# A change to a kernel

A Trainium2 kernel in raw Bass. Each change is traced through the code before it is run; then its result is given, and at the end why.

## The inputs

From the reference program:

~~~python
D_MODEL = 1024
BATCH = 1
SEQ = 256
DEPTH = 2
CHUNK = 64
N_PREV_CHUNKS = 8
BAND = CHUNK * (N_PREV_CHUNKS + 1)
MAX_REL = 128
HEAD_DIM = 64
MIX_WIDTH = D_MODEL
D_SB = MIX_WIDTH // 2
D_CA = MIX_WIDTH - D_SB
H_SB = D_SB // HEAD_DIM
H_CA = D_CA // HEAD_DIM
SB_QBLOCK = 128
D_FF = int(round(8 * D_MODEL / 3 / 256)) * 256
FFN_RESIDUAL = 0.5
ALPHA = (2 * DEPTH) ** 0.25
BETA_INIT = (8 * DEPTH) ** -0.25
LN_EPS = 1e-5
RMS_EPS = 1e-6
kernel_name = "hybrid_stickbreak_chunkattn_macaron_deepnorm"
_drawn_inputs = setup_inputs
def setup_inputs(seed: int = 0) -> dict:
    key = jax.random.key(seed)
    ks = jax.random.split(key, 32)
    f32 = jnp.float32
    L, D, F = DEPTH, D_MODEL, D_FF
    std_d = D ** -0.5
    std_f = F ** -0.5
    def nrm(k, shape, std):
        return jax.random.normal(k, shape, f32) * std
    def gain(k, shape):
        return 1.0 + 0.02 * jax.random.normal(k, shape, f32)
    x = jax.random.normal(ks[0], (BATCH, SEQ, D), f32)
    w_in = jnp.concatenate([
        nrm(ks[1], (L, D, D_SB), std_d),
        nrm(ks[2], (L, D, D_SB), std_d),
        nrm(ks[3], (L, D, D_SB), std_d * BETA_INIT),
        nrm(ks[4], (L, D, D_CA), std_d),
        nrm(ks[5], (L, D, D_CA), std_d),
        nrm(ks[6], (L, D, D_CA), std_d * BETA_INIT),
    ], axis=-1)
    return {
        "x": x,
        "ffn1_w_gate": nrm(ks[7], (L, D, F), std_d),
        "ffn1_w_up": nrm(ks[8], (L, D, F), std_d),
        "ffn1_w_down": nrm(ks[9], (L, F, D), std_f * BETA_INIT),
        "ln1_g": gain(ks[10], (L, D)),
        "ln1_b": 0.02 * jax.random.normal(ks[11], (L, D), f32),
        "w_in": w_in,
        "rel_bias": 0.1 * jax.random.normal(ks[12], (L, H_CA, 2 * MAX_REL + 1), f32),
        "sb_out_g": gain(ks[13], (L, D_SB)),
        "ca_out_g": gain(ks[14], (L, D_CA)),
        "w_out": nrm(ks[15], (L, MIX_WIDTH, D), MIX_WIDTH ** -0.5 * BETA_INIT),
        "ln2_g": gain(ks[16], (L, D)),
        "ln2_b": 0.02 * jax.random.normal(ks[17], (L, D), f32),
        "ffn2_w_gate": nrm(ks[18], (L, D, F), std_d),
        "ffn2_w_up": nrm(ks[19], (L, D, F), std_d),
        "ffn2_w_down": nrm(ks[20], (L, F, D), std_f * BETA_INIT),
        "ln3_g": gain(ks[21], (L, D)),
        "ln3_b": 0.02 * jax.random.normal(ks[22], (L, D), f32),
    }
def setup_inputs(seed=0):
    import zlib
    import numpy as np
    out = dict(_drawn_inputs(seed))
    spreads = {}
    factors = {}
    for name, (base, spread) in spreads.items():
        noise = np.random.default_rng([zlib.crc32(name.encode()), seed]).standard_normal(out[name].shape)
        drawn = base * np.exp(spread * noise) if base else spread * noise
        out[name] = __import__('jax').numpy.asarray(drawn.astype(out[name].dtype))
    for name, factor in factors.items():
        out[name] = (out[name] * factor).astype(out[name].dtype)
    return out
~~~

## The kernel

This version passes the check below. Parts that the changes do not touch are left out, as marked.

~~~python
from contextlib import ExitStack
import numpy as np
import concourse.bass as bass
from concourse import mybir
ALU = mybir.AluOpType
ACT = mybir.ActivationFunctionType
F32 = mybir.dt.float32
F32R = mybir.dt.float32r
AX_X = mybir.AxisListType.X
P = 128
D = 1024
T = 256
# ... lines 13 to 20 left out
UW = 2048
# ... lines 22 to 26 left out
FFN_UNITS = 3 * FP
WIN_UNITS = 12
WOUT_UNITS = 4
UNITS = 2 * FFN_UNITS + WIN_UNITS + WOUT_UNITS
SLOT_AT = (UW, 2 * UW, 0, 3 * UW)
def at(slot, c=slice(0, UW)):
    return slice(SLOT_AT[slot] + c.start, SLOT_AT[slot] + c.stop)
# ... lines 34 to 38 left out
FFN_BASE = (0, FFN_UNITS + WIN_UNITS + WOUT_UNITS)
# ... lines 40 to 43 left out
    seen, before = [0, 0, 0], []
# ... lines 45 to 67 left out
def trunk(nc, x_in, first_in, stream, ln_gb, mix_g, rel_band, out):
    ctx = ExitStack()
    with ctx:
# ... lines 71 to 76 left out
        raw = sb("raw", [P, 3, UW])
        w_hi = sb("w_hi", [P, 4 * UW], F32R)
        w_lo = sb("w_lo", [P, 4 * UW], F32R)
# ... lines 80 to 122 left out
        S = [bank[6], bank[7]]
# ... lines 124 to 128 left out
        hi_ready = sem("hi_ready")
        next_first_hi = sem("next_first_hi")
        lo_ready = sem("lo_ready")
# ... lines 132 to 138 left out
        first_hi = sem("first_hi")
        first_lo = sem("first_lo")
# ... lines 141 to 218 left out
        def used(l, rel):
            return l * UNITS + (rel + 4)
        def split(l, rel):
            return l * UNITS + (rel + 4)
# ... lines 223 to 232 left out
        def phase(l, p):
            return l * 3 + p
# ... lines 235 to 238 left out
        HALVES = [slice(0, UW // 2), slice(UW // 2, UW)]
        CHUNKS = ((0, 1), (1, 2), (2, 3), (3, 4), (4, 6), (6, 8))
# ... lines 241 to 250 left out
        FIRST_LO = 2 * len(CHUNKS)
# ... lines 252 to 255 left out
        def _(sp):
            def load(slot, n, back=3):
                sp.wait_ge(lo_ready, n + (4 - back))
                fetch(slot, n)
            def fetch(slot, n):
                if slot == 0:
                    for c, ready in zip(HALVES, (half_ready, raw_ready[0])):
                        sp.dma_start(raw[:, 0, c], stream[n][:, c]).then_inc(ready, 16)
                else:
                    sp.dma_start(raw[:, slot, :], stream[n]).then_inc(raw_ready[slot], 16)
            def ffn_loads(l, f):
                first = l * UNITS + FFN_BASE[f]
# ... lines 268 to 282 left out
                    sp.wait_ge(wsum_done, 3 * seven_step(l, f, j + 1) + 3)
                    fetch(1, first + 3 * j + 10)
                load(0, first + 3 * SF + 3)
                load(2, first + FFN_UNITS - 1)
            for q, (k0, k1) in enumerate(CHUNKS):
                sp.dma_start(chunk[q], first_in[:, 768 * k0:768 * k1]).then_inc(chunk_ready[q], 16)
            for c, ready in zip(HALVES, (g1_half_ready, raw_ready[2])):
                sp.dma_start(raw[:, 2, c], stream[2][:, c]).then_inc(ready, 16)
            sp.sem_inc(lo_ready, 5)
            with sp.Fori(0, DEPTH) as l:
                ffn_loads(l, 0)
                with sp.Fori(0, WIN_UNITS // 3) as i:
                    for s in range(3):
                        load(s, l * UNITS + ATT0 + i * 3 + s)
                for a in range(WOUT_UNITS):
                    rel = ATT0 + WIN_UNITS + a
                    load(SLOT[rel], l * UNITS + rel, back=2 if a == 0 else 3)
                for s in range(3):
                    load(s, l * UNITS + FFN_BASE[1] + s, back=2 if s == 1 else 3)
                ffn_loads(l, 1)
                for s in range(3):
                    load(s, l * UNITS + UNITS + s)
            for tb in range(2):
                for half in range(2):
                    cols = slice(512 * half, 512 * half + 512)
                    sp.wait_ge(xn_done, 4 * (3 * DEPTH) + (2 * tb + half + 1))
                    sp.dma_start(out[tb * P:(tb + 1) * P, cols], xn[:, tb, cols]).then_inc(stored, 16)
            sp.wait_ge(stored, 64)
        @block.gpsimd
        def _(pool):
            nc.gpsimd.memset(ident, 0.0).then_inc(consts, 1)
            nc.gpsimd.memset(neg_tri, -1.0).then_inc(consts, 1)
            nc.gpsimd.memset(neg_one, -1.0).then_inc(consts, 1)
            nc.gpsimd.memset(eps[:, 0:1], LN_EPS).then_inc(consts, 1)
            nc.gpsimd.memset(eps[:, 1:2], RMS_EPS).then_inc(consts, 1)
            nc.gpsimd.memset(head_mean, 0.0).then_inc(consts, 1)
            pool.wait_ge(consts, 6)
            nc.gpsimd.affine_select(out=ident, in_=ident, compare_op=ALU.not_equal, fill=1.0,
                                    base=0, pattern=[[-1, P]], channel_multiplier=1).then_inc(consts, 1)
            nc.gpsimd.affine_select(out=neg_tri, in_=neg_tri, compare_op=ALU.is_ge, fill=0.0,
                                    base=0, pattern=[[-1, P]], channel_multiplier=1).then_inc(consts, 1)
            pool.wait_ge(consts, 8)
            nc.gpsimd.memset(head_mean[0:HD, 0:HD], 1.0 / HD).then_inc(consts, 1)
            pool.wait_ge(consts, 9)
            nc.gpsimd.memset(head_mean[HD:P, HD:P], 1.0 / HD).then_inc(consts, 1)
            def load_lnp(l, p):
                pool.wait_ge(xn_done, phase(l, p) * 4 + 4)
                pool.dma_start(lnp[:, :, :], ln_gb[phase(l, p)].partition_broadcast(P)).then_inc(lnp_ready, 16)
            def wait_alone(semaphore, value):
                pool.wait_ge(semaphore, value)
                pool.sem_inc(pool_steps, 1)
            def causal(tiles, b, done):
                view = sb_view(tiles, b)[:, :, 0:P]
                nc.gpsimd.affine_select(out=view, in_=view, compare_op=ALU.is_gt, fill=0.0, base=0,
                                        pattern=[[0, len(SB_BANKS[b][1])], [1, P]],
                                        channel_multiplier=-1).then_inc(done, 1)
            pool.wait_ge(raw_ready[1], 64)
            pool.dma_start(xn[:, :, :], x_in.rearrange("(b p) d -> p b d", p=P)).then_inc(x_loaded, 16)
            pool.wait_ge(x_loaded, 16)
            pool.sem_inc(xn_done, 4)
            for l in range(DEPTH):
                wait_alone(lo_ready, split(l, 15))
                load_lnp(l, 0)
                pool.dma_start(mixg[:, :], mix_g[l]).then_inc(att_par, 16)
                pool.dma_start(band[:, :, :], rel_band[l]).then_inc(att_par, 16)
                wait_alone(att_par, (l + 1) * 32)
                nc.gpsimd.tensor_scalar(mixg[:, :], mixg[:, :], -0.5, None, ALU.mult).then_inc(gain_ready, 1)
                nc.gpsimd.memset(band[0:64, :, 192:256], NEG).then_inc(band_ready, 1)
                load_lnp(l, 1)
                for b in range(7):
                    if b < 6:
                        wait_alone(sp_done, l * 6 + (b + 1))
                        causal(stick_t, b, spm_done)
# ... lines 356 to 361 stand in the diff
            nc.scalar.preload_act_table(ACT.Silu)
            act.sem_inc(unit_used, 3)
            def split_hi(l, rel, slot, filled, into=None, after=None):
                act.wait_ge(raw_ready[slot], loaded(l, slot, filled))
                if slot == 0:
                    act.wait_ge(half_ready, loaded(l, slot, filled))
                act.wait_ge(unit_used, used(l, rel - 3 if after is None else after))
                nc.scalar.activation(w_hi[:, at(slot if into is None else into)], raw[:, slot, :],
                                     ACT.Copy).then_inc(hi_ready, 1)
            def split_pure_hi():
                nc.scalar.activation(w_hi[:, at(1, seven(0, 3))], raw[:, 1, 512:2048], ACT.Copy).then_inc(hi_part, 1)
            def split_differences_hi(l, f, j):
                act.wait_ge(wsum_done, 3 * seven_step(l, f, j) + 1)
                nc.scalar.activation(w_hi[:, at(1, seven(3, 2))], wsum[:, 0:1024], ACT.Copy).then_inc(hi_part, 1)
            def split_last_parts_hi(l, f, j):
                act.wait_ge(wsum_done, 3 * seven_step(l, f, j) + 3)
                nc.scalar.activation(w_hi[:, at(1, seven(5, 2))], wsum[:, 1024:2048], ACT.Copy).then_inc(hi_ready, 1)
            def split_second_hi(l, filled, after, into):
                act.wait_ge(raw_ready[1], loaded(l, 1, filled))
                act.wait_ge(unit_used, used(l, after))
                for c, done in zip(HALVES, (first_hi, hi_ready)):
                    nc.scalar.activation(w_hi[:, at(into, c)], raw[:, 1, c], ACT.Copy).then_inc(done, 1)
            def w_in_hi(l, a):
                split_hi(l, ATT0 + a, SLOT[ATT0 + a], FILLED[ATT0 + a], into=W_IN_AT[a],
                         after=ATT0 + (1 if a == 4 else a - 4))
            def w_out_hi(l, i):
                rel = ATT0 + WIN_UNITS + i
                split_hi(l, rel, SLOT[rel], FILLED[rel], into=W_OUT_AT[i], after=ATT0 + (9, 9, 11, 11)[i])
            def x_hi(count, g):
                tb, half = divmod(g, 2)
                act.wait_ge(xt_done, (count - 1) * 4 + (g + 1))
                nc.scalar.activation(xT_hi[:, 4 * half:4 * half + 4, tb * P:(tb + 1) * P],
                                     bank[g][:, :].rearrange("p (c t) -> p c t", c=4),
                                     ACT.Copy).then_inc(xhi_done, 1)
            def rstd(l, p, tb):
                n = phase(l, p) * 2 + tb
                act.wait_ge(ln_step, n * LN_STEPS + LN_MEAN)
                nc.scalar.activation(flat(scratch), xn[:, tb, :], ACT.Square, bias=sums[:, tb, 2:3],
                                     accum_out=sums[:, tb, 3:4]).then_inc(var_done, 1)
                act.wait_ge(var_done, n + 1)
                nc.scalar.activation(lt[:, tb, 0:1], sums[:, tb, 3:4], ACT.Ln, scale=1.0 / D,
                                     bias=eps[:, 0:1]).then_inc(lnv_done, 1)
                act.wait_ge(lnv_done, n + 1)
                nc.scalar.activation(lt[:, tb, 1:2], lt[:, tb, 0:1], ACT.Exp, scale=-0.5).then_inc(rstd_done, 1)
            def after_ln(l, p):
                count = phase(l, p + 1)
                rstd(l, p, 0)
                if count == 3 * DEPTH:
                    rstd(l, p, 1)
                    return
                x_hi(count, 0)
                x_hi(count, 1)
                rstd(l, p, 1)
                if p > 0:
                    nc.scalar.preload_act_table(ACT.Silu)
                x_hi(count, 2)
                x_hi(count, 3)
            def ffn(l, f):
                base = FFN_BASE[f]
                first = FILLED[base:base + 3]
                def silu(j, rel):
                    act.wait_ge(unit_used, used(l, base + rel))
                    nc.scalar.activation(sg, bank[0][:, :], ACT.Silu).then_inc(silu_done, 1)
                def silu_rows(r, tb, done):
                    act.wait_ge(*((unit_used, used(l, base + 1)) if tb else (row_done, r + 1)))
                    c = slice(tb * 256, tb * 256 + 256)
                    gate = slice(0, 256) if f else slice(256, 512)
                    nc.scalar.activation(sg[:, c], bank[4 + tb][:, gate], ACT.Silu).then_inc(done, 1)
                def high_h(j):
                    act.wait_ge(hsum_done, seven_step(l, f, j) + 1)
                    nc.scalar.activation(h_hi[:, :, :], hs[:, 1:8, :], ACT.Copy).then_inc(hhi_done, 1)
                def first_unit_hi():
                    act.wait_ge(raw_ready[1], loaded(l, 1, first[1] + 1))
                    act.wait_ge(unit_used, used(l, base + 1))
                    split_pure_hi()
                r = phase(l, 2 * f) - 1
                if r < 0:
                    for half, c in enumerate(HALVES):
                        act.wait_ge((g1_half_ready, raw_ready[2])[half], 16)
                        nc.scalar.activation(w_hi[:, at(2, c)], raw[:, 2, c],
                                             ACT.Copy).then_inc((first_hi, hi_ready)[half], 1)
                    silu(0, 0)
                    for half, c in enumerate(HALVES):
                        act.wait_ge((half_ready, raw_ready[0])[half], 16)
                        nc.scalar.activation(w_hi[:, at(0, c)], raw[:, 0, c],
                                             ACT.Copy).then_inc((first_hi, hi_ready)[half], 1)
# ... lines 448 to 531 left out
                if r < 3 * DEPTH - 2:
                    act.wait_ge(half_ready, loaded(l, 0, first[0] + FP))
                    act.wait_ge(unit_used, used(l, base + 3 * SF + 1))
                    for c, ready, done in zip(HALVES, (half_ready, raw_ready[0]), (next_first_hi, hi_ready)):
                        act.wait_ge(ready, loaded(l, 0, first[0] + FP))
                        nc.scalar.activation(w_hi[:, at(3, c)], raw[:, 0, c], ACT.Copy).then_inc(done, 1)
# ... lines 538 to 612 left out
            def attention(l):
                r = phase(l, 1) - 1
# ... lines 615 to 683 left out
                split_hi(l, FFN_BASE[1], 0, FILLED[FFN_BASE[1]], into=0, after=ATT0 + 12)
                mixed_hi(l, 1, 1)
                split_second_hi(l, FILLED[FFN_BASE[1] + 1], ATT0 + 13, 3)
            for q in range(len(CHUNKS)):
# ... lines 688 to 690 left out
                for s in range(2):
                    nc.scalar.activation(w_hi[:, at(s, w_chunk(q))], chunk_part(q, 1 + s),
                                         ACT.Copy).then_inc(hi_ready if q == len(CHUNKS) - 1 else first_hi, 1)
# ... lines 694 to 701 left out
        def _(dve):
            def split_lo(l, rel, slot):
                dve.wait_ge(hi_ready, l * UNITS + (rel + 1))
                nc.vector.tensor_tensor(w_lo[:, at(slot)], raw[:, slot, :], w_hi[:, at(slot)].bitcast(F32),
                                        ALU.subtract).then_inc(lo_ready, 1)
            def split_up_lo(l, rel, c):
                cols = slice(c * P, (c + 1) * P)
                dve.wait_ge(hi_ready, l * UNITS + (rel + 1))
                raw_c, hi_c, lo_c = (t.rearrange("p (k d) -> p k d", k=KC)[:, :, cols]
                                     for t in (raw[:, 0, :], w_hi[:, at(0)], w_lo[:, at(0)]))
                nc.vector.tensor_tensor(lo_c, raw_c, hi_c.bitcast(F32),
                                        ALU.subtract).then_inc((up_lo_first, lo_ready)[c], 1)
            def split_lo_into(l, rel, slot, into):
                dve.wait_ge(hi_ready, l * UNITS + (rel + 1))
                nc.vector.tensor_tensor(w_lo[:, at(into)], raw[:, slot, :], w_hi[:, at(into)].bitcast(F32),
                                        ALU.subtract).then_inc(lo_ready, 1)
            def weight_differences(l, f, j, filled):
                dve.wait_ge(raw_ready[1], loaded(l, 1, filled))
                dve.wait_ge(lo_ready, split(l, FFN_BASE[f] + 3 * j + 1))
                r = raw[:, 1, :].rearrange("p (s d) -> p s d", s=4)
                nc.vector.tensor_tensor(wsum[:, 0:1024].rearrange("p (s d) -> p s d", s=2),
                                        r[:, 0, :].unsqueeze(1).to_broadcast([P, 2, 512]), r[:, 1:3, :],
                                        ALU.subtract).then_inc(wsum_done, 1)
            def weight_chain(l, f, j):
                n = 3 * seven_step(l, f, j)
                dve.wait_ge(wsum_done, n + 1)
                nc.vector.tensor_tensor(wsum[:, 1024:1536], raw[:, 1, 1024:1536], wsum[:, 0:512],
                                        ALU.subtract).then_inc(wsum_done, 1)
                dve.wait_ge(wsum_done, n + 2)
                nc.vector.tensor_tensor(wsum[:, 1536:2048], raw[:, 1, 1536:2048], wsum[:, 1024:1536],
                                        ALU.subtract).then_inc(wsum_done, 1)
# ... lines 733 to 735 left out
            def split_pure_lo(l, f, j):
                c = at(1, seven(0, 3))
                dve.wait_ge(hi_part, 2 * seven_step(l, f, j) + 1)
                nc.vector.tensor_tensor(w_lo[:, c], raw[:, 1, 512:2048], w_hi[:, c].bitcast(F32),
                                        ALU.subtract).then_inc(lo_part, 1)
            def split_differences_lo(l, f, j):
                c = at(1, seven(3, 2))
                dve.wait_ge(hi_part, 2 * seven_step(l, f, j) + 2)
                nc.vector.tensor_tensor(w_lo[:, c], wsum[:, 0:1024], w_hi[:, c].bitcast(F32),
                                        ALU.subtract).then_inc(lo_part, 1)
            def split_last_parts_lo(l, rel):
                c = at(1, seven(5, 2))
                dve.wait_ge(hi_ready, l * UNITS + (rel + 1))
                nc.vector.tensor_tensor(w_lo[:, c], wsum[:, 1024:2048], w_hi[:, c].bitcast(F32),
                                        ALU.subtract).then_inc(lo_ready, 1)
            def split_half_lo(half, slot=0, into=0):
                c = HALVES[half]
                nc.vector.tensor_tensor(w_lo[:, at(into, c)], raw[:, slot, c], w_hi[:, at(into, c)].bitcast(F32),
                                        ALU.subtract).then_inc((first_lo, lo_ready)[half], 1)
            def split_second_lo(l, p, rel, into, halves=(0, 1)):
                for half in halves:
                    dve.wait_ge(*((hi_ready, l * UNITS + (rel + 1)) if half else
                                  (first_hi, phase(l, p) + FIRST_HI + 2)))
                    split_half_lo(half, 1, into)
            def w_out_lo(l, i):
                split_lo_into(l, ATT0 + WIN_UNITS + i, SLOT[ATT0 + WIN_UNITS + i], W_OUT_AT[i])
            def x_lo(count, groups):
                for g in groups:
                    tb, half = divmod(g, 2)
                    dve.wait_ge(xhi_done, (count - 1) * 4 + (g + 1))
                    part = slice(4 * half, 4 * half + 4), slice(tb * P, (tb + 1) * P)
                    nc.vector.tensor_tensor(xT_lo[:, part[0], part[1]],
                                            bank[g][:, :].rearrange("p (c t) -> p c t", c=4),
                                            xT_hi[:, part[0], part[1]].bitcast(F32),
                                            ALU.subtract).then_inc(xlo_done, 1)
            def layer_norm(l, p):
                dve.wait_ge(xn_done, phase(l, p) * 4 + 4)
                dve.wait_ge(lnp_ready, phase(l, p) * 16 + 16)
                halves = [slice(512 * half, 512 * half + 512) for half in range(2)]
                final = phase(l, p + 1) == 3 * DEPTH
                def normalised(tb, half):
                    cols = halves[half]
                    nc.vector.scalar_tensor_tensor(out=xn[:, tb, cols], in0=centred[:, tb, cols],
                                                   scalar=lt[:, tb, 4:5], in1=lnp[:, 1, cols],
                                                   op0=ALU.mult, op1=ALU.add).then_inc(xn_done, 1)
                for tb in range(2):
                    n = phase(l, p) * 2 + tb
                    k = [0]
                    def done(ins):
                        k[0] += 1
                        ins.then_inc(ln_step, 1)
                    def after(count):
                        dve.wait_ge(ln_step, n * LN_STEPS + count)
                    for half, cols in enumerate(halves):
                        if p != 1:
                            dve.wait_ge(m_read, (2 * l + p // 2) * 8 + 8)
                        dve.wait_ge(y_done, n * 2 + (half + 1))
                        done(nc.vector.scalar_tensor_tensor(out=xn[:, tb, cols], in0=xn[:, tb, cols],
                                                            scalar=ALPHA if p == 1 else 1.0,
                                                            in1=(Y if p == 1 else FFN_Y)[tb][half][:, :],
                                                            op0=ALU.mult, op1=ALU.add,
                                                            accum_out=sums[:, tb, half:half + 1]))
                        if final and tb == 1 and half == 0:
                            normalised(0, 0)
                    after(k[0])
                    minus_mean = sums[:, tb, 2:3]
                    done(nc.vector.tensor_scalar(minus_mean, sums[:, tb, 0:1], sums[:, tb, 1:2], -1.0 / D,
                                                 ALU.add, ALU.mult))
                    assert k[0] == LN_MEAN
                    after(k[0])
                    for cols in halves:
                        done(nc.vector.scalar_tensor_tensor(out=centred[:, tb, cols], in0=xn[:, tb, cols],
                                                            scalar=minus_mean, in1=lnp[:, 0, cols],
                                                            op0=ALU.add, op1=ALU.mult))
                    more = tb == 1 and not final
                    if final and tb == 1:
                        normalised(0, 1)
                    if more:
                        x_lo(phase(l, p + 1), (0,))
                    dve.wait_ge(var_done, n + 1)
                    done(nc.vector.tensor_scalar(lt[:, tb, 2:3], sums[:, tb, 3:4], -0.5 / D, -0.5 * LN_EPS,
                                                 ALU.mult, ALU.add))
                    after(k[0])
                    dve.wait_ge(rstd_done, n + 1)
                    y = lt[:, tb, 1:2]
                    done(nc.vector.tensor_scalar(lt[:, tb, 3:4], y, y, lt[:, tb, 2:3], ALU.mult, ALU.mult))
                    after(k[0])
                    done(nc.vector.tensor_scalar(lt[:, tb, 4:5], lt[:, tb, 3:4], 1.5, y, ALU.add, ALU.mult))
                    assert k[0] == LN_STEPS
                    after(k[0])
                    for half in range(2):
                        if half == 1 and more:
# ... lines 828 to 835 stand in the diff
                n = 2 * l + f
                both, three = wsum[:, 0:512], wsum[:, 512:1024]
                def add(tb, half, block, first=False, after=0):
                    cols = slice(512 * half, 512 * half + 512)
                    if after:
                        dve.wait_ge(m_read, n * 8 + after)
                    nc.vector.scalar_tensor_tensor(out=xn[:, tb, cols], in0=xn[:, tb, cols],
                                                   scalar=ALPHA if first else 1.0, in1=block,
                                                   op0=ALU.mult, op1=ALU.add).then_inc(m_read, 1)
                if part == 0:
                    dve.wait_ge(xn_done, phase(l, 2 * f) * 4 + 4)
                    dve.wait_ge(m_done, n * 4 + 1)
                    nc.vector.tensor_copy(both, M[1][:, :]).then_inc(m_read, 1)
                    add(1, 1, M[1][:, :], first=True)
                elif part == 1:
                    dve.wait_ge(m_done, n * 4 + 2)
                    add(1, 0, M[5][:, :], first=True)
                elif part == 2:
                    dve.wait_ge(m_done, n * 4 + 4)
                    nc.vector.tensor_tensor(both, both, M[6][:, :], ALU.add).then_inc(m_read, 1)
                    dve.wait_ge(m_read, n * 8 + 4)
                    nc.vector.tensor_tensor(three, both, M[7][:, :], ALU.add).then_inc(m_read, 1)
                else:
                    add(1, 0, both, after=4)
                    add(0, 1, three, first=True, after=5)
                    add(0, 0, three, first=True, after=5)
            def ffn(l, f):
                base = FFN_BASE[f]
                def gated(j, rel, source, first=False):
                    if not first:
                        dve.wait_ge(hlo_done, it(l, f, j))
                    dve.wait_ge(silu_done, it(l, f, j) + 1)
                    dve.wait_ge(unit_used, used(l, base + rel))
                    four = "p (c b t) -> p c b t"
                    nc.vector.scalar_tensor_tensor(out=h_pair, in0=sg.rearrange(four, c=2, b=2), scalar=0.5,
                                                   in1=source[:, :].rearrange(four, c=2, b=2), op0=ALU.mult,
                                                   op1=ALU.mult).then_inc(hf_done, 1)
                def up_sum(j, c):
                    dve.wait_ge(up_copied, 2 * wide(l, f, j) + c + 1)
                    nc.vector.tensor_tensor(ez[:, c, 0:T], ez[:, c, 0:T], ez[:, c, T:2 * T],
                                            ALU.add).then_inc(up_summed, 1)
                    if c == 0:
                        dve.wait_ge(hlo_done, it(l, f, j))
                        dve.wait_ge(silu_done, it(l, f, j) + 1)
                    dve.wait_ge(up_summed, 2 * ((2 * l + f) * (SF - 1) + j - 2) + c + 1)
                    two = "p (b t) -> p b t"
                    last = nc.vector.scalar_tensor_tensor(out=h_pair[:, c, :, :],
                                                          in0=sg[:, c * T:(c + 1) * T].rearrange(two, b=2), scalar=0.5,
                                                          in1=ez[:, c, 0:T].rearrange(two, b=2), op0=ALU.mult,
                                                          op1=ALU.mult)
                    if c == 1:
                        last.then_inc(hf_done, 1)
                def h_sums(j):
                    dve.wait_ge(hf_done, it(l, f, j) + 1)
                    n = 2 * seven_step(l, f, j)
                    nc.vector.tensor_tensor(hs[:, 2, :], hs[:, 6, :], hs[:, 0, :], ALU.add).then_inc(hsum_step, 1)
                    nc.vector.tensor_tensor(hs[:, 4, :], hs[:, 0, :], hs[:, 1, :], ALU.subtract)
                    dve.wait_ge(hsum_step, n + 1)
                    nc.vector.tensor_tensor(hs[:, 3, :], hs[:, 2, :], hs[:, 1, :], ALU.subtract).then_inc(hsum_step, 1)
                    dve.wait_ge(hsum_step, n + 2)
                    nc.vector.tensor_tensor(hs[:, 5, :], hs[:, 7, :], hs[:, 3, :], ALU.subtract).then_inc(hsum_done, 1)
                def low_h(j):
                    dve.wait_ge(hhi_done, it(l, f, j) + 1)
                    nc.vector.tensor_tensor(h_lo[:, :, :], hs[:, 1:8, :], h_hi[:, :, :].bitcast(F32),
                                            ALU.subtract).then_inc(hlo_done, 1)
                def gated_rows(r, tb):
                    dve.wait_ge(*((silu_done, it(l, f, 0) + 1) if tb else (row_silu, r + 1)))
                    c = slice(tb * 256, tb * 256 + 256)
                    nc.vector.scalar_tensor_tensor(out=row_out[:, c], in0=sg[:, c], scalar=0.5,
                                                   in1=bank[4 + tb][:, slice(256, 512) if f else slice(0, 256)],
                                                   op0=ALU.mult, op1=ALU.mult).then_inc(row_h_done, 1)
                r = 2 * l + f - 1
                if r < 0:
                    for half in range(2):
                        dve.wait_ge(*((hi_ready, 3) if half else (first_hi, FIRST_HI + 1)))
                        split_half_lo(half, 2, 2)
                    gated(0, 1, bank[7], first=True)
                    h_sums(0)
                    for half in range(2):
                        dve.wait_ge(*((hi_ready, 4) if half else (first_hi, FIRST_HI + 2)))
                        split_half_lo(half)
                    weight_sums(l, f, 0, FILLED[base + 1] + 1)
                    split_pure_lo(l, f, 0)
# ... lines 919 to 924 stand in the diff
                    gated_rows(r, 0)
                    gated_rows(r, 1)
                    split_lo(l, base + 3, 0)
                    h_sums(0)
                    split_pure_lo(l, f, 0)
                    split_differences_lo(l, f, 0)
                    low_h(0)
                for j in range(1):
                    split_last_parts_lo(l, base + 3 * j + 4)
                    if j == 0 and r < 0:
                        gated(j + 1, 3 * j + 3, bank[6])
                        split_lo(l, base + 3 * j + 5, 2)
                        weight_sums(l, f, j + 1, FILLED[base + 1] + 2 + j)
                    elif j == 0:
                        split_lo(l, base + 3 * j + 5, 2)
                        gated(j + 1, 3 * j + 3, bank[7])
                        weight_sums(l, f, j + 1, FILLED[base + 1] + 2 + j)
                    h_sums(j + 1)
                    split_pure_lo(l, f, j + 1)
                    if r < 0:
                        low_h(j + 1)
                        split_up_lo(l, base + 3 * j + 6, 0)
                        split_up_lo(l, base + 3 * j + 6, 1)
                        split_differences_lo(l, f, j + 1)
                    else:
                        split_differences_lo(l, f, j + 1)
                        low_h(j + 1)
                        split_up_lo(l, base + 3 * j + 6, 0)
                        split_up_lo(l, base + 3 * j + 6, 1)
                def gate_sum(j):
                    dve.wait_ge(gate_copied, 2 * wide_gate(l, f, j) + 2)
                    nc.vector.tensor_tensor(gate_sums[:, :, 0:T], gate_sums[:, :, 0:T], gate_sums[:, :, T:2 * T],
                                            ALU.add).then_inc(gate_summed, 1)
                def low_parts(j):
                    split_up_lo(l, base + 3 * j + 3, 0)
                    split_differences_lo(l, f, j)
                    split_up_lo(l, base + 3 * j + 3, 1)
                    low_h(j)
                    split_last_parts_lo(l, base + 3 * j + 4)
                    gate_sum(j)
                def next_unit(j):
                    weight_sums(l, f, j + 1, FILLED[base + 1] + 2 + j)
                    split_lo(l, base + 3 * j + 5, 2)
                    up_sum(j + 1, 0)
                    split_pure_lo(l, f, j + 1)
                    up_sum(j + 1, 1)
                    h_sums(j + 1)
                split_last_parts_lo(l, base + 7)
                next_unit(1)
                with dve.Fori(2, SF - 1) as j:
                    low_parts(j)
                    next_unit(j)
                low_parts(SF - 1)
                split_lo(l, base + 3 * SF + 2, 2)
                gather(l, f, 0)
                up_sum(SF, 0)
                gather(l, f, 1)
                up_sum(SF, 1)
                gather(l, f, 2)
                split_lo(l, base + 3 * SF + 3, 0)
                dve.wait_ge(hhi_done, it(l, f, SF) + 1)
                nc.vector.tensor_tensor(h_lo[:, 0:4, :].rearrange("p (c b) t -> p c b t", c=2), h_pair,
                                        h_hi[:, 0:4, :].bitcast(F32).rearrange("p (c b) t -> p c b t", c=2),
                                        ALU.subtract).then_inc(hlo_done, 1)
                gather(l, f, 3)
                split_lo(l, base + 3 * SF + 4, 1)
                split_lo(l, base + 3 * SF + 5, 2)
                last = 2 * l + f == 2 * DEPTH - 1
                if not last:
                    dve.wait_ge(next_first_hi, 2 * l + f + 1)
                    c = at(3, HALVES[0])
                    nc.vector.tensor_tensor(w_lo[:, c], raw[:, 0, HALVES[0]], w_hi[:, c].bitcast(F32), ALU.subtract)
                gated(FP - 1, 3 * SF + 3, M[1])
                if not last:
                    dve.wait_ge(hi_ready, l * UNITS + (base + FFN_UNITS + 1))
                    c = at(3, HALVES[1])
                    nc.vector.tensor_tensor(w_lo[:, c], raw[:, 0, HALVES[1]], w_hi[:, c].bitcast(F32),
                                            ALU.subtract).then_inc(lo_ready, 1)
                dve.wait_ge(hhi_done, it(l, f, FP - 1) + 1)
                nc.vector.tensor_tensor(hl_lo[:, :, :].rearrange("p c (b t) -> p c b t", b=2), h_pair,
                                        hl_hi[:, :, :].bitcast(F32).rearrange("p c (b t) -> p c b t", b=2),
                                        ALU.subtract).then_inc(hlo_done, 1)
                if not last:
                    split_second_lo(l, 2 * f + 1, base + FFN_UNITS + 1, 0)
# ... lines 1009 to 1015 left out
            def softplus_lo(l, b):
                heads = SB_BANKS[b][1]
                dve.wait_ge(sp_hi_done, l * 6 + (b + 1))
                nc.vector.tensor_tensor(by_head(SP_LO[SP_AT[b]], heads), sb_view(stick_t, b),
                                        by_head(SP_HI[SP_AT[b]], heads).bitcast(F32),
                                        ALU.subtract).then_inc(sp_lo_done, 1)
# ... lines 1022 to 1048 left out
            def square_lo(l, part, i):
                dve.wait_ge(sq_hi_done, l * 4 + (2 * part + i + 1))
                nc.vector.tensor_tensor(SP_LO[i], ez[:, i, :], SP_HI[i].bitcast(F32),
                                        ALU.subtract).then_inc(sq_lo_done, 1)
# ... lines 1053 to 1072 left out
            def mixed_lo(l, part, i):
                dve.wait_ge(mhi_done, l * 4 + (2 * part + i + 1))
                c = slice(4 * part + 2 * i, 4 * part + 2 * i + 2)
                nc.vector.tensor_tensor(xT_lo[:, c, :], qT[:, c, :], xT_hi[:, c, :].bitcast(F32),
                                        ALU.subtract).then_inc(mlo_done, 1)
# ... lines 1078 to 1085 left out
            def attention(l):
# ... lines 1087 to 1149 left out
                split_lo_into(l, FFN_BASE[1], 0, 0)
                split_second_lo(l, 2, FFN_BASE[1] + 1, 3, (0,))
            for q in range(len(CHUNKS)):
                k = slice(CHUNKS[q][0], CHUNKS[q][1])
                dve.wait_ge(x_chunk_hi, q + 1)
                nc.vector.tensor_tensor(xT_lo[:, k, :], x_chunk(q), xT_hi[:, k, :].bitcast(F32),
                                        ALU.subtract).then_inc(x_chunk_lo, 1)
                for s in range(2):
                    c = at(s, w_chunk(q))
                    last = q == len(CHUNKS) - 1
                    dve.wait_ge(*((hi_ready, s + 1) if last else (first_hi, 2 * q + s + 1)))
                    nc.vector.tensor_tensor(w_lo[:, c], chunk_part(q, 1 + s), w_hi[:, c].bitcast(F32),
                                            ALU.subtract).then_inc(first_lo, 1)
# ... lines 1163 to 1170 left out
        def _(pe):
# ... lines 1172 to 1175 left out
            def columns(l, rel, slot, out_bank, halves=(0, 1)):
                pe.wait_ge(lo_ready, split(l, rel))
                for c in halves:
                    for kc in range(KC):
                        w = slice(kc * 256 + c * P, kc * 256 + (c + 1) * P)
                        last = three(out_bank[:, c * T:(c + 1) * T], (w_hi[:, at(slot, w)], w_lo[:, at(slot, w)]),
# ... lines 1182 to 1185 left out
            def value_rows(l, part, tb, half):
                a = 8 + 2 * part
                if half == 0:
                    pe.wait_ge(unit_evac, l * WIN_UNITS + (a + tb - 1))
                    pe.wait_ge(lo_ready, split(l, ATT0 + a + 1))
                t = slice(tb * P, (tb + 1) * P)
                c0 = UW if part == 0 else 0
                w = [tile[:, :].rearrange("p (s c) -> p s c", s=2)[:, :, c0:c0 + UW] for tile in (w_hi, w_lo)]
# ... lines 1194 to 1200 left out
            def down(slot, hi, lo, c0, tbs, start=False, stop=False, halves=(0, 1), turn=None):
                for tb in tbs:
                    for half in halves:
                        for c in range(2):
# ... lines 1205 to 1208 left out
                            last = three(Y[tb][half][:, :], (hi[:, c0 + c, t], lo[:, c0 + c, t]),
                                         (w_hi[:, at(slot, w)], w_lo[:, at(slot, w)]),
                                         start and c == 0, stop and c == 1)
                return last
            def pair(slot, h, tb, half, stop=False, turn=None):
                for c in range(2):
# ... lines 1215 to 1217 left out
                    w = at(slot, slice(c * D + half * 512, c * D + half * 512 + 512))
                    last = three(FFN_Y[tb][half][:, :], (h[0][:, a, :], h[1][:, a, :]), (w_hi[:, w], w_lo[:, w]),
# ... lines 1220 to 1228 left out
            def row_products(l, rel, tb, count, turn=None):
                t = slice(tb * P, (tb + 1) * P)
                w = [tile[:, :].rearrange("p (s c) -> p s c", s=2)[:, :, UW:] for tile in (w_hi, w_lo)]
# ... lines 1232 to 1234 left out
                pe.wait_ge(hi_ready, l * UNITS + (rel + 2))
# ... lines 1236 to 1239 left out
                pe.wait_ge(lo_ready, split(l, rel + 1))
# ... lines 1241 to 1258 left out
            def first_three(l):
                def products(slot, into, kcs, w, x):
                    for c in range(2):
                        for kc in kcs:
                            last = plain(into[:, c * T:(c + 1) * T],
                                         w[:, at(slot, slice(kc * 256 + c * P, kc * 256 + (c + 1) * P))], x[:, kc, :],
                                         start=w is w_hi and x is xT_hi and kc == 0 and c == 0,
                                         stop=w is w_lo and kc == KC - 1)
                    return last
                def all_three(slot, into, kcs, x_lo_at, w_lo_at):
                    products(slot, into, kcs, w_hi, xT_hi)
                    if x_lo_at:
                        pe.wait_ge(x_chunk_lo, x_lo_at)
                    products(slot, into, kcs, w_hi, xT_lo)
                    pe.wait_ge(*w_lo_at)
                    return products(slot, into, kcs, w_lo, xT_hi)
                for q, (k0, k1) in enumerate(CHUNKS):
                    pe.wait_ge(x_chunk_hi, q + 1)
                    final = q == len(CHUNKS) - 1
                    for s, into in ((0, bank[0]), (1, bank[7])):
                        pe.wait_ge(*((hi_ready, s + 1) if final else (first_hi, 2 * q + s + 1)))
                        last = all_three(s, into, range(k0, k1), 0 if s else q + 1,
                                         (first_lo, 2 * q + s + 1))
# ... lines 1282 to 1284 left out
                for half in range(2):
                    pe.wait_ge(*((hi_ready, 3) if half else (first_hi, FIRST_HI + 1)))
                    last = all_three(2, bank[0], range(4 * half, 4 * half + 4), 0,
                                     (lo_ready, split(0, 2)) if half else (first_lo, FIRST_LO + 1))
# ... lines 1289 to 1294 left out
            def wide_half(o, slot, c):
                for kc in range(KC):
                    w = at(slot, slice(kc * 256 + c * P, kc * 256 + (c + 1) * P))
                    if kc % 2 == 0:
                        plain(o[:, :], w_hi[:, w], xT[:, :, kc, :], start=kc == 0)
                        last = plain(o[:, 0:T], w_lo[:, w], xT_hi[:, kc, :])
                    else:
                        plain(o[:, 0:T], w_lo[:, w], xT_hi[:, kc, :])
                        last = plain(o[:, :], w_hi[:, w], xT[:, :, kc, :], stop=kc == KC - 1)
# ... lines 1304 to 1307 left out
            def ffn(l, f, count):
                base = FFN_BASE[f]
# ... lines 1310 to 1313 left out
                def gate_half(j, c):
                    if c == 0:
                        pe.wait_ge(lo_ready, split(l, base + 3 * j + 2))
# ... lines 1317 to 1320 left out
                def up_half(j, c, first=False):
# ... lines 1322 to 1327 left out
                    else:
                        pe.wait_ge(lo_ready, split(l, base + 3 * j + 3))
                        pe.wait_ge(up_copied, 2 * wide(l, f, j + 1) + 1)
                    wide_half(bank[0], 0, c).then_inc(unit_used if c else up_first, 1)
                def product(m, start=False, signal=None, parts=(0, 1, 2)):
                    a, b = WINOGRAD[m]
                    w = at(1, seven(b))
                    h = (h_hi[:, a, :], h_hi[:, a, :], h_lo[:, a, :])
                    d = (w_hi[:, w], w_lo[:, w], w_hi[:, w])
# ... lines 1337 to 1344 left out
                def step(j, stop=False, first=False):
# ... lines 1346 to 1358 left out
                    pe.wait_ge(lo_ready, split(l, base + 3 * j + 4))
# ... lines 1360 to 1383 left out
                for i, m in enumerate(order):
# ... lines 1385 to 1388 left out
                    elif i == 5:
                        pe.wait_ge(lo_ready, split(l, base + 4))
# ... lines 1391 to 1403 left out
                pe.wait_ge(lo_ready, split(l, base + FFN_UNITS - 2))
                pe.wait_ge(m_read, (2 * l + f) * 8 + 3)
                hl = [t[:, :, :].rearrange("p c (b t) -> p (c b) t", b=2) for t in (hl_hi, hl_lo)]
                for tb in range(2):
# ... lines 1408 to 1411 left out
                    if tb == 0:
                        pe.wait_ge(hlo_done, it(l, f, FP))
                        pe.wait_ge(lo_ready, split(l, base + FFN_UNITS - 1))
# ... lines 1415 to 1493 left out
            def w_in(l, a, halves=(0, 1)):
                if a >= 3 and halves[0] == 0:
                    pe.wait_ge(unit_evac, l * WIN_UNITS + (a - 1))
                pe.wait_ge(lo_ready, split(l, ATT0 + a))
# ... lines 1498 to 1501 left out
            def attention(l):
                first_pair(l, ATT0, phase(l, 1), 1)
# ... lines 1504 to 1547 left out
                for i in range(2):
                    pe.wait_ge(mlo_done, l * 4 + (i + 1))
                    pe.wait_ge(lo_ready, split(l, rels[i]))
# ... lines 1551 to 1559 left out
                for tb in range(2):
                    for i in (2, 3):
                        if tb == 0:
                            pe.wait_ge(mlo_done, l * 4 + (i + 1))
                            pe.wait_ge(lo_ready, split(l, rels[i]))
                        for half in range(2):
                            turn = (tb, i, half) == (1, 3, 1)
                            last = down(W_OUT_AT[i], xT_hi, xT_lo, 2 * i, (tb,), stop=i == 3,
                                        halves=(half,), turn=phase(l, 2) if turn else None)
# ... lines 1569 to 1573 left out
            for l in range(DEPTH):
                ffn(l, 0, phase(l, 0))
                attention(l)
                ffn(l, 1, phase(l, 2))
# ... lines 1578 to 1629 left out
~~~

## The check

Each version is built for the chip and then run in the instruction-level simulator with its race detector on. The run must end, and the outputs must be finite and agree with the reference within bounds. A version can fail by a data race, a semaphore race, a deadlock, NaN or inf, wrong values, a read of memory that it has not written, or a refusal by the build. The simulator fills memory that was never written with NaN and refuses most reads of bytes that still belong to an earlier tile. The race detector takes semaphore waits and drains, with what follows from them, as order. Queue order serves between TensorE's matmuls and transposes, except in the row-tile case below; on another engine it does not order a compute instruction's write after an earlier compute instruction's read, whatever the distance. It also counts as data races, when nothing orders them, two engines on one PSUM bank and 32-partition quadrant, reads included; two matmuls from different row tiles of one tiling mode into one bank and quadrant; and two Pool instructions in which different Q7 cores both read or both write the same 16 partitions, the cores being counted from each operand's start partition. A wait on an engine's compute instruction covers its earlier compute instructions. Most reads of SBUF or PSUM bytes last written under another tensor's name are refused, padding included.

## Change 1, to the kernel above

~~~diff
--- before.py
+++ after.py
@@ -356,6 +356,11 @@
                     if b > 0:
                         wait_alone(w_done, l * 6 + b)
                         causal(stick_t, b - 1, wm_done)
+                wait_alone(hi_ready, l * UNITS + (FFN_BASE[1] + 2))
+                wait_alone(first_lo, phase(l, 2) + FIRST_LO + 2)
+                c = at(3, HALVES[1])
+                nc.gpsimd.tensor_tensor(w_lo[:, c], raw[:, 1, HALVES[1]], w_hi[:, c].bitcast(F32),
+                                        ALU.subtract).then_inc(lo_ready, 1)
                 load_lnp(l, 2)
         @block.scalar
         def _(act):
@@ -828,8 +833,6 @@
                             x_lo(phase(l, p + 1), (1,))
                         if tb == 1 or not final:
                             normalised(tb, half)
-                    if p == 1 and tb == 0:
-                        split_second_lo(l, 2, FFN_BASE[1] + 1, 3, (1,))
                 if not final:
                     x_lo(phase(l, p + 1), (2, 3))
             def gather(l, f, part):
@@ -919,6 +922,8 @@
                     low_h(0)
                     split_differences_lo(l, f, 0)
                 else:
+                    if f:
+                        dve.wait_ge(lo_ready, split(l, base + 1))
                     weight_differences(l, f, 0, FILLED[base + 1] + 1)
                     split_lo(l, base + 2, 2)
                     weight_chain(l, f, 0)
~~~

### Trace

1. The hunks in order.
   - Pool: two `wait_alone` calls, on `hi_ready` and `first_lo`. Then a `tensor_tensor` subtract into `w_lo[:, at(3, HALVES[1])]` from `raw[:, 1, HALVES[1]]` and `w_hi`, incrementing `lo_ready`. It stands before `load_lnp(l, 2)`.
   - DVE `layer_norm`: the `p == 1 and tb == 0` call of `split_second_lo(..., (1,))` is removed, with its wait on `hi_ready` and its `lo_ready` increment.
   - DVE `ffn`, r >= 0 branch: for f = 1, a wait `lo_ready >= split(l, base + 1)` is added.

2. `lo_ready` numbering. `sp.sem_inc(lo_ready, 5)` stands for units 0 and 1, whose low parts increment `first_lo` only. `split(0, 1)` = 5, so unit rel complete means rel + 4. Unit 2 comes from `split_half_lo(1, 2, 2)` and gives 6, which agrees. With B = FFN_BASE[1], in layer 0 unit B gives B+4 and unit B+1 gives B+5; layer 1 adds UNITS. Pool's increment is therefore B+5, as the removed one was.

3. `first_lo` numbering. The chunk loop gives 12 = FIRST_LO. The two half-0 splits in the r < 0 path give 13 and 14. The end of ffn(0,0) calls `split_second_lo(l, 1, ...)`, giving 15. `split_second_lo(l, 2, ..., (0,))` in attention gives 16 = phase(0,2) + 12 + 2. The end of ffn(0,1) gives 17, ffn(1,0) 18, attention 19 = phase(1,2) + 14. The wait names exactly the DVE half-0 split.

4. Can the two engines incrementing `lo_ready` swap places? DVE issues `split_lo_into(l, B, 0, 0)` (B+4) and then the half-0 split. A wait on the latter covers the former, so Pool's increment follows B+4. After it, the printed part of `layer_norm(l, 1)` has no `lo_ready` increment. In ffn(l,1) the new wait stops DVE at B+5 before `split_lo(l, base + 2, 2)`, and `weight_differences` waits for the same value. Only Pool can supply B+5, so the semaphore-race suspicion is answered by the `first_lo` wait on one side and the DVE wait on the other.

5. Reads on Pool. `hi_ready >= l*UNITS + B + 2` is the second increment of `split_second_hi(l, ..., ATT0 + 13, 3)`. ACT waited `raw_ready[1]` first, so both the loaded raw half and the written `w_hi` half precede the subtract.

6. Does running earlier expose the old `w_lo` slot 3? The old call came after `y_done` waits for tb 0; Pool has none. ACT waits `unit_used` for ATT0+13 before overwriting `w_hi` slot 3. `down` takes its hi and lo weights from one slot, and DVE already writes half 0 of `w_lo` slot 3 on that authority before `layer_norm`. `hi_ready` carries the same order to Pool for half 1. Units 2 and 3 of W_out may still run, but slot 3 has by then been released by that wait.

7. What overwrites Pool's sources? A raw slot 1 refill with unit B+4 through `load` waits `lo_ready >= B+5`, which needs Pool's completion. The first trips of `ffn_loads` are left out. The later `fetch(1, ...)` waits `wsum_done`, and `weight_differences` precedes that behind B+5. `w_hi` and `w_lo` slot 3 are rewritten only at the end of ffn, far behind the same value.

8. Reader: `row_products` waits `lo_ready >= split(l, rel + 1)`, which for rel = B is B+5. PE thus sees Pool's half, and DVE's half through step 4.

9. Deadlock? Before its waits Pool has finished the causal loop and `load_lnp(l, 1)`, so `layer_norm(l, 1)` has its parameters. ACT's high split and DVE's half 0 are attention work needing nothing later from Pool. `load_lnp(l, 2)` already waits for `xn_done` from the end of that layer norm. DVE waits for B+5 in ffn only after its half 0. No cycle arises, in layer 0 or 1.

10. Operands: three SBUF views of [128, 1024], all starting at partition 0, no PSUM. The Trainium skill's GPSIMD page lists elementwise `tensor_tensor` as ordinary, slower work, with each core on its own 16 partitions. The output stays F32R as under DVE, the inputs fp32. Neighbours `causal` and `load_lnp` touch other tensors. Sharing SBUF ports with DVE costs time, not order. Extra `pool_steps` increments meet no printed wait.

11. Weighing: the riskiest access is Pool's early write of `w_lo` slot 3 half 1, closed by `act.wait_ge(unit_used, used(l, after))` through `hi_ready`. The two-engine `lo_ready` is ordered both ways. The forecast is a pass, with residual risk in left-out lines.

Verdict before the run: it passes the check (chance of passing: 86 in 100).

### Result

The version passed the check. It also gave the right result on a Trainium2 chip.

## Why change 1 passed

A near version failed with a data race:

~~~text
RaceCondition: Single-core race (core 0)
WRITE(raw) without proper synchronization with prior op READ(raw) which is DVE instruction #327, but this WRITE is only synchronized with DVE instructions through #326. The current op is SDMA packets on HWDGE queue of SP (qSPDynamicHW) engines 0,1,2,3,4,5,6,7,8,9,10,11,12,13,14,15 (#75 on engine 0).
Prior Instruction I-2577 : DVE TensorTensor wait:S[first_hi]>=14 out=[dt.float32r@w_lo_set+6144:[[8192, 128], [1, 1024]]] in=[dt.float32@raw_set+2048:[[6144, 128], [1, 1024]], dt.float32@w_hi_set+6144:[[8192, 128], [1, 1024]]] op=AluOpType.subtract  update:S[first_lo]++1
[cut]
~~~

From that version to this one:

~~~diff
--- before.py
+++ after.py
@@ -358,5 +358,5 @@
                         causal(stick_t, b - 1, wm_done)
                 wait_alone(hi_ready, l * UNITS + (FFN_BASE[1] + 2))
-                wait_alone(lo_ready, split(l, FFN_BASE[1]))
+                wait_alone(first_lo, phase(l, 2) + FIRST_LO + 2)
                 c = at(3, HALVES[1])
                 nc.gpsimd.tensor_tensor(w_lo[:, c], raw[:, 1, HALVES[1]], w_hi[:, c].bitcast(F32),
~~~

The weak spot is the refill of raw slot 1. Moving the second half to Pool splits unit FFN_BASE[1] + 1 (B + 1) over two engines. DVE still reads `raw[:, 1, HALVES[0]]` and signals only `first_lo`, while `load` waits only for `lo_ready`. Before the change both halves ran on DVE, and by the check's rule a wait on an instruction covers earlier ones, so the second half's `lo_ready` covered the first.

Now Pool supplies that increment. `wait_alone(first_lo, phase(l, 2) + FIRST_LO + 2)` names DVE's half 0: 2 + 12 + 2 = 16 in layer 0. Whoever sees B + 5 on `lo_ready` is therefore also behind DVE's read.

The near version waited for `split(l, FFN_BASE[1])`, that is B + 4 in layer 0, met by `split_lo_into(l, FFN_BASE[1], 0, 0)`, which DVE issues just before half 0. Its message names an SP-queue write of `raw` against DVE #327, ordered only through #326. #327 reads `raw_set+2048`, 1024 elements, which is slot 1 half 0, and updates `first_lo`; #326 is likely that `split_lo_into`. The write is likely unit B + 4, whose `load` waits for B + 5. The rule is the checker's, shown by the message.

The trace in hindsight. The forecast was right. Step 3 decided it: it counted `first_lo` to 16 and 19 and matched the wait to DVE's half 0. Step 4 used that wait only to order the two engines' `lo_ready` increments, for which B + 4 would have been enough. Step 7 asked only about "Pool's sources" and did not follow DVE's read of the other half of the same slot, the pair the near version raced on; step 8 carried half 0 through, but for PE.

One sentence of step 7 is false: slot 3 of `w_hi` and `w_lo` is not "rewritten only at the end of ffn". The parts at `at(1, seven(0, 3))`, `at(1, seven(3, 2))` and `at(1, seven(5, 2))` are 1536, 1024 and 1024 columns wide; laid end to end from slot 1 at `2 * UW` they take 3584 columns and run past `3 * UW` into slot 3. The writes that reach slot 3 wait, directly or through `hi_part` and `hi_ready`, for `wsum_done`, which `weight_differences` raises only behind B + 5, so the step's conclusion stands. Step 6 rests on `W_OUT_AT`, and step 7 on the first trips of `ffn_loads`, both left out. The pass settles the doubts about deadlock and Pool's early write for the simulator, and the chip run gave the right result.

To carry over. When part of a job moves to another engine and takes along the semaphore that frees a shared buffer, check that the new signaller waits for the last read of the part left behind, not for the instruction before it.
